# Scheduling order of each tile's first sigmoid on the scalar queue in the hand-trimmed GLU kernel

A Trainium2 kernel in Tile, reviewed for correctness before it was run.

## The reference

~~~python
import numpy as np
def setup_inputs():
    return {
        "x": np.random.randn(8192, 8192).astype(np.float32),
    }
def reference(x: np.ndarray) -> np.ndarray:
    a, b = np.split(x, 2, axis=-1)
    return a * (1 / (1 + np.exp(-b)))
import numpy as _np_drawn
_drawn = setup_inputs
def setup_inputs():
    _np_drawn.random.seed(32211537)
    return _drawn()
~~~

## The kernel before

This version passed the check below.

~~~python
from contextlib import ExitStack
import concourse.bass as bass
import concourse.tile as tile
from concourse import mybir
from concourse._compat import with_exitstack
def _tiles(ctx, tc, x, out):
    nc = tc.nc
    P = nc.NUM_PARTITIONS
    DEP = mybir.DependencyInfo(mybir.DependencyClass.Sync, mybir.DependencyReason.DATA)
    fp32 = mybir.dt.float32
    SIG = mybir.ActivationFunctionType.Sigmoid
    n_rows, n_cols = x.shape
    half = n_cols // 2
    R = 2
    SLOTS = 2
    n_tiles = n_rows // (P * R)
    x_t = x.rearrange("(n p r) m -> n p (r m)", p=P, r=R)
    out_t = out.rearrange("(n p r) m -> n p (r m)", p=P, r=R)
    pool = ctx.enter_context(tc.tile_pool(name="io", bufs=1))
    xs = [pool.tile([P, R * n_cols], fp32, name=f"x_sb{k}") for k in range(SLOTS)]
    os = [pool.tile([P, R * half], fp32, name=f"o_sb{k}") for k in range(SLOTS)]
    def implied(later, *earlier):
        for e in earlier:
            tc.declare_no_dep(later.ins, e.ins, reason="follows from the waits that are kept")
    gone = [{k: [] for k in ("loads", "sigs", "muls", "stores")} for _ in range(SLOTS)]
    last_stores = [[] for _ in range(SLOTS)]
    for i in range(n_tiles):
        old = gone[i % SLOTS]
        freed = last_stores[i % SLOTS]
        now = {k: [] for k in old}
        rows = xs[i % SLOTS].rearrange("p (r h m) -> p r h m", r=R, h=2)
        packed = os[i % SLOTS].rearrange("p (r m) -> p r m", r=R)
        load = nc.sync.dma_start(out=xs[i % SLOTS], in_=x_t[i])
        implied(load, *old["loads"], *old["sigs"])
        now["loads"].append(load)
        if i == 0:
            parts = [(slice(r, r + 1), slice(0, half)) for r in range(R)]
        elif i < n_tiles - 1:
            parts = [(slice(0, R), slice(0, half))]
        else:
            w = half // 4
            parts = [
                (slice(r, r + 1), slice(c * w, (c + 1) * w)) for r in range(R) for c in range(4)
            ]
        for k, (r, c) in enumerate(parts):
            b = rows[:, r, 1, c]
            sig = nc.scalar.activation(out=b, in_=b, func=SIG)
            mul = nc.vector.tensor_mul(out=packed[:, r, c], in0=rows[:, r, 0, c], in1=b)
            implied(sig, *old["sigs"], *old["muls"], *old["loads"])
            implied(mul, *old["muls"], *old["loads"], *now["loads"])
            if k > 0 or i % 2 == 1:
                implied(mul, *old["stores"])
            else:
                implied(mul, *(s for s in old["stores"] if s not in freed))
            if k == 0 and i % 2 == 1:
                for s in freed:
                    tc.add_manual_dep(sig.ins, s.ins.name, DEP, reason="frees the output slot")
            now["sigs"].append(sig)
            now["muls"].append(mul)
            if i == n_tiles - 1:
                cols = slice(r.start * half + c.start, r.start * half + c.stop)
                store = nc.scalar.dma_start(out=out_t[i, :, cols], in_=os[i % SLOTS][:, cols])
                now["stores"].append(store)
        if i < n_tiles - 1:
            now["stores"].append(nc.scalar.dma_start(out=out_t[i], in_=os[i % SLOTS]))
        for s in now["stores"]:
            implied(s, *old["loads"], *old["sigs"], *old["muls"], *now["loads"], *now["sigs"])
        for k in old:
            old[k] += now[k]
        last_stores[i % SLOTS] = now["stores"]
@with_exitstack
def kernel_body(
    ctx: ExitStack,
    tc: tile.TileContext,
    x: bass.AP,
    out: bass.AP,
):
    nc = tc.nc
    with ExitStack() as pools:
        _tiles(pools, tc, x, out)
    tc.close()
    tc.compile()
    blocks = nc.main_func.blocks
    entry, body = blocks[0].instructions, blocks[1].instructions
    SP = mybir.EngineType.SP
    at = next(k for k, i in enumerate(body) if i.engine == SP)
    load = body[at]
    assert load.opcode == "DMACopy" and not load.sync_info.on_wait
    del body[at]
    where = next(k for k, i in enumerate(entry) if i.engine == SP and i.opcode == "Drain")
    entry.insert(where, load)
_INS = ['x']
_OUTS = [((8192, 4096), 'float32')]
def kernel(**inputs):
    import numpy as _np
    import concourse.bacc as _bacc
    import concourse.tile as _tile
    from concourse import mybir as _mybir
    from concourse.bass_utils import run_bass_kernel_spmd as _run
    nc = _bacc.Bacc("TRN2", target_bir_lowering=False, num_devices=1)
    arrays, args = {}, []
    for name in _INS:
        a = _np.ascontiguousarray(inputs[name])
        if a.dtype.kind in "iu":
            a = a.astype(_np.int64)
        arrays[f"in_{name}_dram"] = a
        args.append(nc.dram_tensor(f"in_{name}_dram", a.shape, _mybir.dt.from_np(a.dtype), kind="ExternalInput").ap())
    for i, (shape, dtype) in enumerate(_OUTS):
        dt = _mybir.dt.from_np(_np.dtype(dtype))
        args.append(nc.dram_tensor(f"out_{i}_dram", shape, dt, kind="ExternalOutput").ap())
    with _tile.TileContext(nc) as tc:
        kernel_body(tc, *args)
    r = _run(nc, [arrays], core_ids=[0])
    got = tuple(r.results[0][f"out_{i}_dram"] for i in range(len(_OUTS)))
    return got[0]
~~~

## The change

The kernel computes `a * sigmoid(b)` over 32 row blocks, with two input and two output buffers, loads on the sync queue, and both sigmoids and stores on the scalar queue. Waits that follow from other waits are declared away by hand. The change asks the scheduler to leave the first sigmoid of each tile where the program puts it. The previous tile's store is then issued ahead of that sigmoid, and the sigmoid that carries the output-slot wait leads its tile.

~~~diff
--- before.py
+++ after.py
@@ -54,8 +54,10 @@
                 implied(mul, *(s for s in old["stores"] if s not in freed))
             if k == 0 and i % 2 == 1:
                 for s in freed:
                     tc.add_manual_dep(sig.ins, s.ins.name, DEP, reason="frees the output slot")
+            if k == 0:
+                tc.keep_in_program_order(sig)
             now["sigs"].append(sig)
             now["muls"].append(mul)
             if i == n_tiles - 1:
                 cols = slice(r.start * half + c.start, r.start * half + c.stop)
~~~

## The check

The check is the build for the chip, then a run in the instruction-level simulator with its race detector on. The run must end, and the outputs must be finite and agree with the reference within bounds. The ways it can end:

A. it passes
B. a data race: two accesses to the same memory (SBUF, PSUM or DRAM) that nothing orders, a PSUM bank conflict among them
C. a semaphore race: a wait that different increments can meet, or an increment or clear that is not ordered with a wait and can change what the wait sees
D. deadlock or hang: instructions wait on each other for ever, whether the build finds the cycle, the simulator stops, or the run times out
E. NaN or inf turns up in an output or on the way
F. wrong values: finite, but they differ from the reference by more than the check allows
G. a read of memory that was never written or still holds another tile's data, or an access out of bounds
H. the build refuses the kernel: no space, an operand or instruction that the hardware rules do not allow, or a check of the builder such as low-precision accumulation
I. the chip stops the program with an error

## The review, before the run

**What moves.** `tc.keep_in_program_order(sig)` runs once per tile, at `k == 0`, so 32 of the 40 sigmoids (2 + 30 + 8) are pinned. No operand, slice or buffer changes. The question is whether the new order can make a cycle or invalidate a wait removed by `implied`.

**Cycle.** Every kept edge points backwards in trace order.
- `load i` waits on the muls of tile i-2.
- `sig i` waits on `load i` and, for odd i, on the stores of i-2.
- `mul i` waits on its sig and, for even i, on the stores of i-2.
- `store i` waits on its muls.

The pin places `store i-1` before `sig i` on the scalar queue. That store needs `mul i-1`, which needs `sig i-1`, and that is already earlier on the same queue. At i = 3 the sigmoid waits for `store 1`, issued before `sig 2`. Program order satisfies every edge, so no deadlock follows. The tiles are allocated once, so no slot release can join a cycle.

**xs slots.** The load overwrites what the old muls and sigs touched. `implied(load, *old["loads"], *old["sigs"])` leaves the mul waits, and each mul waited for its sig. The sig then waits on the new load, which covers the old muls. The mul reads the `a` half from the same load its sig waited for. Safe.

**os slots, even tiles.** The first mul keeps its wait on `freed`. Only tile 0 has several parts among the even tiles, and nothing is freed there. Safe.

**os slots, odd tiles.** The mul drops all old stores, and the wait sits on the first sig through `add_manual_dep(sig.ins, s.ins.name, DEP, ...)`. Tiles 3 to 29 have one part, so mul follows sig directly.

Tile 31 has eight parts. `sig(31,1..7)` do not wait on `store 29`, so their muls are safe only if those sigs run after `sig(31,0)`, or the muls themselves run after `mul(31,0)` on the vector engine. Pinning `sig(31,0)` can only support that order. Older stores are covered in turn: `sig 29` waited for `store 27`, and so on back.

**Stores.** Each waits on its muls. The last tile's eight stores write disjoint quarter-row columns; `r.start * half + c.start` matches the packed layout. DRAM rows are written once.

**Semaphores.** There are no hand-written increments or waits. If the schedule shifts, the builder recomputes ticks from the same edges. Loads stay on the sync queue in the same order, so the moved first load still has opcode `DMACopy` and no wait, and the assertion holds.

**Space.** Two 64 KiB and two 32 KiB buffers per partition make 192 KiB. The Trainium skill, "SBUF — State Buffer", gives about 208 KiB usable. Unchanged.

**Numerics and uninitialised reads.** Float32 throughout, in-place sigmoid over identical views, and every part is covered by its load and written before its store. Unchanged.

**Least trust.** The pin call itself. It receives `sig`, where `declare_no_dep` and `add_manual_dep` receive `.ins`; a missing method or wrong argument type would stop the build. It also follows a manual Sync edge from a store on the same scalar queue. If the pin recorded an order-only edge over that one, `mul 3` could overwrite `os[1]` while `store 1` still reads it. Finally, `implied(s, ..., *now["sigs"])` declares no dependency between a store and the sig just pinned before it, which a strict builder might reject. Nothing in the code shows any of these happening: the pin asks for an order, while the other two calls deal with data waits.

Chances: A 75%, B 6%, C 3%, D 4%, E 0.5%, F 1%, G 0.5%, H 9%, I 1%.

Forecast: A.

## The result

The version failed with a data race.

~~~text
RaceCondition: Single-core race (core 0)
WRITE(o_sb1_61) without proper synchronization with prior op READ(o_sb1_61) that updates DMAHW4_49 to 128, but this WRITE only waited on DMAHW4_49 >= 112. The prior op is SDMA packets on HWDGE queue of Activation (qActDynamicHW) engines 0,1,2,3,4,5,6,7,8,9,10,11,12,13,14,15 (#29 on engine 0).
Prior Instruction I-183 : ACT DMACopy wait:S[DVE_49]>=31 out=[dt.float32@out_0_dram_set+30408704:[[8192, 128], [1, 8192]]] in=[dt.float32@o_sb1_61_set:[[8192, 128], [1, 8192]]] queue=qActDynamicHW mode=Copy oob_is_err=True cce_op=AluOpType.bypass single_packet=False ant_dge_precooked=True  update:S[DMAHW4_49]+=16
Current Instruction I-193 : DVE TensorTensor wait:S[Activation_49]>=33 out=[dt.float32@o_sb1_61_set+1024:[[8192, 128], [1, 1024]]] in=[dt.float32@x_sb1_59_set+1024:[[16384, 128], [1, 1024]], dt.float32@x_sb1_59_set+5120:[[16384, 128], [1, 1024]]] op=AluOpType.mult  update:S[DVE_49]++1
~~~

## The repair

A later version passed the same check. Against the failing version:

~~~diff
--- before.py
+++ after.py
@@ -42,29 +42,28 @@
             parts = [
                 (slice(r, r + 1), slice(c * w, (c + 1) * w)) for r in range(R) for c in range(4)
             ]
+        def store(cols):
+            ins = nc.scalar.dma_start(out=out_t[i, :, cols], in_=os[i % SLOTS][:, cols])
+            now["stores"].append(ins)
+        chunks = []
         for k, (r, c) in enumerate(parts):
             b = rows[:, r, 1, c]
             sig = nc.scalar.activation(out=b, in_=b, func=SIG)
             mul = nc.vector.tensor_mul(out=packed[:, r, c], in0=rows[:, r, 0, c], in1=b)
             implied(sig, *old["sigs"], *old["muls"], *old["loads"])
             implied(mul, *old["muls"], *old["loads"], *now["loads"])
-            if k > 0 or i % 2 == 1:
-                implied(mul, *old["stores"])
-            else:
-                implied(mul, *(s for s in old["stores"] if s not in freed))
-            if k == 0 and i % 2 == 1:
+            by_sigmoid = i % 2 == 1 and len(parts) == 1
+            implied(mul, *(s for s in old["stores"] if by_sigmoid or s not in freed))
+            if by_sigmoid:
                 for s in freed:
                     tc.add_manual_dep(sig.ins, s.ins.name, DEP, reason="frees the output slot")
-            if k == 0:
-                tc.keep_in_program_order(sig)
+            tc.keep_in_program_order(sig)
             now["sigs"].append(sig)
             now["muls"].append(mul)
-            if i == n_tiles - 1:
-                cols = slice(r.start * half + c.start, r.start * half + c.stop)
-                store = nc.scalar.dma_start(out=out_t[i, :, cols], in_=os[i % SLOTS][:, cols])
-                now["stores"].append(store)
-        if i < n_tiles - 1:
-            now["stores"].append(nc.scalar.dma_start(out=out_t[i], in_=os[i % SLOTS]))
+            chunks.append(slice(r.start * half + c.start, r.start * half + c.stop))
+            if i == n_tiles - 1 and k > 0:
+                store(chunks[k - 1])
+        store(chunks[-1] if i == n_tiles - 1 else slice(0, R * half))
         for s in now["stores"]:
             implied(s, *old["loads"], *old["sigs"], *old["muls"], *now["loads"], *now["sigs"])
         for k in old:
~~~

## Which parts matter

Each of these was run through the same check:

- only the part of the repair at lines 45 to 45 (from `for k, (r, c) in enumerate(parts):`) of the failing version: failed with a data race, as before

## Why

The race is in the last tile, over `os[1]`.

**Which instructions.** The store I-183 writes `out` from element 30408704. A tile holds 256 × 4096 = 1048576 output elements, and 30408704 / 1048576 = 29, so this is the store of tile 29. Its wait `S[DVE_49]>=31` agrees, because tiles 0 to 29 hold 2 + 29 = 31 multiplies.

The multiply I-193 writes `o_sb1` at +1024 for 1024 columns and reads its sigmoid at +5120 = 4096 + 1024. With `w = half // 4` = 1024, that is part k = 1 of tile 31. Counting instructions in trace order from I-183 gives the same result. Tile 30 takes I-184 to I-187, and tile 31 starts with load 188, sig 189, mul 190, store 191, sig 192, mul 193.

**The missing order.** `if k > 0 or i % 2 == 1: implied(mul, *old["stores"])` drops every wait of this multiply on old stores. The only replacement is the manual edge from the stores in `freed` to the sigmoid with `k == 0`. It protects parts 1 to 7 only if their sigmoids follow `sig(31,0)` on the scalar engine, or their multiplies follow `mul(31,0)` on the vector engine. No dependency says either, since the parts use disjoint columns.

**How the order was lost.** `if k == 0: tc.keep_in_program_order(sig)` pins only the sigmoid that carries the wait. The printed wait shows the result. Tiles 0 to 30 hold 2 + 30 = 32 sigmoids, so with `sig(31,0)` first, `sig(31,1)` would be number 34. I-193 waits for `S[Activation_49]>=33`, so its own sigmoid is number 33 and ran ahead of `sig(31,0)`.

The likely reason is that the pin keeps `sig(31,0)` behind store 30, which waits for multiply 30, while `sig(31,1)` needs only load 31. The multiply had then seen `DMAHW4_49` at 112, seven increments of 16. Store 29 brings it to 128, the eighth.

**The version before.** It removed the same waits and passed. Its safety therefore rested on the order the scheduler happened to choose. That schedule is not printed.

**The repair.** `by_sigmoid = i % 2 == 1 and len(parts) == 1` limits the trick to tiles whose only multiply reads the sigmoid that waits. For tile 31 it is false, so `implied(mul, *(s for s in old["stores"] if by_sigmoid or s not in freed))` keeps each part's own dependency on store 29, whatever the sigmoid order. This is real ordering and a cure, not a silenced check.

`tc.keep_in_program_order(sig)` on every sigmoid should also put `sig(31,0)` ahead of its siblings and restore the old argument. Neither of these two pieces was run alone, so the runs do not show whether each suffices.

The lines inserted before the loop (`def store(cols)` and `chunks = []`) do nothing by themselves. That part run alone failed as before. Issuing the last tile's stores one chunk late, through `chunks`, changes where stores stand on the scalar queue and adds no order against store 29. By reading, it does not supply the missing order (not run alone).

**Not settled.** The body of `keep_in_program_order` and both full schedules are not shown. Whether parts 2 to 7 raced too is also open, since the tool names one pair.

## On a chip

The hazard is real on a chip: the multiply may overwrite `os[1]` while the DMA of tile 29 is still reading it, which would put tile 31's values into tile 29's output rows. In the code, store 29 (4 MiB) and load 31 (8 MiB) both wait on multiply 29, so the store may often finish first, but the Trainium skill's page "DMA: Bandwidth & Descriptors" says that only the full completion count shows a transfer is done and that nothing orders DMAs across the 16 engines. No chip run is shown.

## The review in hindsight

The review found the condition that mattered: the muls of `sig(31,1..7)` "are safe only if those sigs run after `sig(31,0)`". It then closed the point with "Pinning `sig(31,0)` can only support that order." That step went wrong. It assumed that a pin on one instruction also holds back the unpinned ones traced after it.

The code showed otherwise. The pin sits under `if k == 0:`, the eight views `rows[:, r, 1, c]` are disjoint, and no edge joins the sigmoids.

The review had itself noted that the pin puts the previous tile's store ahead of the pinned sigmoid. In tile 31, `sig(31,0)` must therefore stand behind store 30 and also wait for store 29, while `sig(31,1)` needs only load 31. The pin can make the carrier of the wait ready later than its siblings, so it can work against the order. Race stood at 6%, and the least-trusted place was put on the call's interface and on an odd edge at tile 3 instead of on tile 31.

## What to carry to other kernels

When a wait is removed because another instruction already waits, name the edge that puts the unprotected instruction after the carrier; a schedule that happened to pass is not such an edge. Pinning one instruction does not hold its unpinned siblings behind it, and they can run ahead of it. Give particular care to the trip that splits its work into several parts, and keep the direct wait there. Compare the count in a printed semaphore wait with the count program order would give, since a difference can reveal a reordering.
